# A change to a kernel

A Trainium2 kernel in Tile for eight cores. Each change is traced through the code before it is run; then its result is given, and at the end why.

## The inputs

From the reference program:

~~~python
D_MODEL = 2048
BATCH = 1
SEQ = 512
DEPTH = 1
D_MIX = D_MODEL
M_WIDTH = D_MIX // 2
M_HEADS = 4
M_HEAD_V = M_WIDTH // M_HEADS
M_HEAD_QK = M_HEAD_V // 2
M_CONV = 4
M_CHUNK = 64
S5_CH = D_MIX - M_WIDTH
S5_GROUP_CH = 16
S5_GROUPS = S5_CH // S5_GROUP_CH
S5_STATE = 64
D_FF = 5504
F_CONV = 3
EPS = 1e-6
C_XM = M_WIDTH
C_V = M_WIDTH
C_O = M_WIDTH
C_I = M_HEADS
C_F = M_HEADS
C_U = S5_CH
IN_COLS = C_XM + C_V + C_O + C_I + C_F + C_U
SPLITS = (C_XM, C_XM + C_V, C_XM + C_V + C_O, C_XM + C_V + C_O + C_I, C_XM + C_V + C_O + C_I + C_F)
kernel_name = "hybrid_mlstm_s5_convffn"
f32 = jnp.float32
_first_inputs = setup_float32
_narrow_inputs = setup_float32
~~~

The reference program's inputs, by name, type and shape, before any split over the cores:

~~~text
x: bfloat16 [1, 512, 2048]
norm_mix_g: bfloat16 [1, 2048]
w_in: bfloat16 [1, 2048, 4104]
m_conv_w: bfloat16 [1, 4, 1024]
m_conv_b: bfloat16 [1, 1024]
w_q: bfloat16 [1, 4, 256, 128]
w_k: bfloat16 [1, 4, 256, 128]
m_i_bias: bfloat16 [1, 4]
m_f_bias: bfloat16 [1, 4]
m_head_g: bfloat16 [1, 1024]
m_skip: bfloat16 [1, 1024]
s5_a_re: bfloat16 [1, 64, 64]
s5_a_im: bfloat16 [1, 64, 64]
s5_log_dt: bfloat16 [1, 64]
s5_b_re: bfloat16 [1, 64, 64, 16]
s5_b_im: bfloat16 [1, 64, 64, 16]
s5_c_re: bfloat16 [1, 64, 16, 64]
s5_c_im: bfloat16 [1, 64, 16, 64]
s5_d: bfloat16 [1, 1024]
s5_w_glu: bfloat16 [1, 1024, 1024]
s5_b_glu: bfloat16 [1, 1024]
w_out: bfloat16 [1, 2048, 2048]
norm_ffn_g: bfloat16 [1, 2048]
w_gate: bfloat16 [1, 2048, 5504]
w_val: bfloat16 [1, 2048, 5504]
f_conv_w: bfloat16 [1, 3, 5504]
f_conv_b: bfloat16 [1, 5504]
w_down: bfloat16 [1, 5504, 2048]
norm_final_g: bfloat16 [2048]
~~~

## The kernel

This version passes the check below. Parts that the changes do not touch are left out, as marked.

~~~python
import math
import concourse.bass as bass
from concourse import mybir
G8 = [list(range(8))]
AF = mybir.ActivationFunctionType
OP = mybir.AluOpType
BF = mybir.dt.bfloat16
F32 = mybir.dt.float32
I32 = mybir.dt.int32
EIGHT = ("core_a", "core_b", "hbm")
HEAD = ("core_a", "core_b")
NH = 2
TH = 256
KC = 8
NCH = TH // KC
FJ = 5
# ... lines 17 to 47 left out
def kernel(tc, ins, outs):
    nc = tc.nc
    out = outs[0]
    V, S, PL, PE, SY = nc.vector, nc.scalar, nc.gpsimd, nc.tensor, nc.sync
# ... lines 52 to 55 left out
    es = ExitStack()
    with es:
        cp = es.enter_context(tc.sbuf_pool(name="cp", bufs=1))
# ... lines 59 to 63 left out
        def T(shape, dt, name, tag=None):
            return cp.tile(shape, dt, name=name, tag=tag or name)
        def W(shape, dt, name, bufs=1):
            return wk.tile(shape, dt, name=name, bufs=bufs)
        def L(shape, dt, name, bufs=2):
            return late[0].tile(shape, dt, name=name, bufs=bufs)
        def accum(name="A"):
            return pA.tile([128, 512], F32, name="A")
        def mix(name="M"):
            return pM.tile([128, 512], F32, name="M")
# ... lines 74 to 77 left out
        def gather(dst, src, stream, pat="R p f -> S p R f"):
            with tc.collective(replica_groups=G8, shared_outs=[dst], sems=1, stream=stream) as cc:
                (r,) = cc.sems
                inc = cc.remote_dma_broadcast_einops(dst, src, remote_sem=r, repeat=pat)
                cc.wait_inc(r, inc, acquire=[dst])
        are = T([128, 4], BF, "are")
# ... lines 84 to 89 left out
        SY.dma_start(out=xt_tok[0], in_=xv[0])
        S.dma_start(out=are[:], in_=ins["s5_a_re"][0].rearrange("(q g) p -> (g p) q", g=2))
        SY.dma_start(out=xt_tok[1], in_=xv[1])
        S.dma_start(out=aim[:], in_=ins["s5_a_im"][0].rearrange("(q g) p -> (g p) q", g=2))
        for g in range(2):
            S.dma_start(out=ldt[g * 64:g * 64 + 64, :], in_=dview[g:g + 1, :].partition_broadcast(64))
        NR = 56
        NA = 16
        NB = 27
        prmb = T([NB - NA, 128], BF, "prmb")
        prmc = T([NR - NB, 128], BF, "prmc")
# ... lines 101 to 109 left out
        wux = T([128, 16, 384], BF, "wux")
        wu = wux[:].rearrange("p k f -> p (k f)")[:, 0:2048].rearrange("p (k f) -> p k f", k=16)
        wxm = wux[:].rearrange("p k f -> p (k f)")[:, 2048:6144].rearrange("p (k f) -> p k f", k=16)
        SY.dma_start(out=prma[0:16, :], in_=ins["norm_mix_g"][0].rearrange("(k p) -> k p", p=128))
        SY.dma_start(out=wu, in_=wiv[:, :, bass.ds(own * 128 + 3080, 128)])
        SY.dma_start(out=bre[:], in_=ins["s5_b_re"][0].rearrange("(q g) p c -> (g p) q c", g=2))
        SY.dma_start(out=bim[:], in_=ins["s5_b_im"][0].rearrange("(q g) p c -> (g p) q c", g=2))
        SY.dma_start(out=cre[:], in_=ins["s5_c_re"][0].rearrange("g c p -> (g c) p"))
        SY.dma_start(out=cim[:], in_=ins["s5_c_im"][0].rearrange("g c p -> (g c) p"))
        SY.dma_start(out=wxm, in_=wiv[:, :, bass.ds(hd2 * 256, 256)])
        wv = T([128, 16, 264], BF, "wv")
        SY.dma_start(out=wv[:, :, 0:256], in_=wiv[:, :, bass.ds(hd2 * 256 + 1024, 256)])
        SY.dma_start(out=wv[:, :, 256:264], in_=wiv[:, :, 3072:3080])
        ifb = T([128, 2], BF, "ifb")
        def late_params():
            def prm(r0, n, src, w=128):
                SY.dma_start(out=prmc[r0 - NB:r0 - NB + n, 0:w], in_=src)
            prm(27, 1, ins["m_head_g"][:, :])
            prm(28, 1, ins["m_skip"][:, :])
            prm(29, 1, ins["s5_b_glu"][:, :])
            prm(30, 2, ins["norm_ffn_g"][0].rearrange("(k p) -> k p", p=128))
            for t in range(3):
                prm(32 + t * 5, 5, ins["f_conv_w"][0, t, 0:640].rearrange("(j p) -> j p", p=128))
            prm(47, 3, ins["f_conv_w"][0][:, 640:688], FR)
            prm(50, 5, ins["f_conv_b"][0, 0:640].rearrange("(j p) -> j p", p=128))
            prm(55, 1, ins["f_conv_b"][:, 640:688], FR)
        SY.dma_start(out=xt_tok[2], in_=xv[2])
        SY.dma_start(out=xt_tok[3], in_=xv[3])
        wqk = T([128, 2, 2, 128], BF, "wqk")
        for i, nm in enumerate(("w_q", "w_k")):
            SY.dma_start(out=wqk[:, i], in_=ins[nm][0, 0].rearrange("(b p) f -> p b f", b=2))
        wo = T([128, 16, 128], BF, "wo")
        SY.dma_start(out=wo[:], in_=wiv[:, :, bass.ds(own * 128 + 2048, 128)])
        wglu = T([128, 8, 128], BF, "wglu")
        SY.dma_start(out=wglu[:], in_=ins["s5_w_glu"][0].rearrange("(k p) f -> p k f", p=128))
        xown = T([128, 4, 256], BF, "xown")
        SY.dma_start(out=xown[:], in_=ins["x"][0].rearrange("(t p) d -> p t d", p=128)[:, :, bass.ds(own * 256, 256)])
        wout = T([128, 16, 256], BF, "wout")
        SY.dma_start(out=wout[:], in_=ins["w_out"][0].rearrange("(k p) f -> p k f", p=128))
        gfr = T([128, 256], BF, "gfr")
        gv = ins["w_gate"][0].rearrange("(k p) f -> p k f", p=128)
        lv = ins["w_val"][0].rearrange("(k p) f -> p k f", p=128)
        dv = ins["w_down"][0].rearrange("(r x) f -> r x f", r=8)
        wg = [T([128, 16, 256], BF, "wga"), None]
        wl = [T([128, 16, 256], BF, "wla"), None]
# ... lines 155 to 157 left out
        def hold(dma, after):
            tc.add_manual_dep(
                dma.ins, after.ins.name,
                mybir.DependencyInfo(mybir.DependencyClass.Sync, mybir.DependencyReason.SCHED_ONLY),
                reason="let the exchange go first")
# ... lines 163 to 173 stand in the diff
            hold(SY.dma_start(out=wc[0][:, :, 0:176], in_=gv[:, :, 512:688]), after)
            hold(SY.dma_start(out=wc[0][:, :, 240:416], in_=lv[:, :, 512:688]), after)
            PL.tensor_copy(wc[0][:, :, 192:240], wc[0][:, :, 368:416])
        def load_down(r0, n, tag, after):
            w = T([128, n, FJ, 256], BF, f"wd{r0}", tag)
            for i in range(n):
                wd[r0 + i] = w[:, i]
                hold(SY.dma_start(out=w[:, i], in_=dv[r0 + i, 0:640].rearrange("(j p) f -> p j f", p=128)), after)
        def load_down_r(after):
            wdr[0] = T([FR, 8, 256], BF, "wdr", "wo")
            hold(SY.dma_start(out=wdr[0][:], in_=dv[:, 640:688].rearrange("r p f -> p r f")), after)
            hold(SY.dma_start(out=gfr[:], in_=ins["norm_final_g"].rearrange("(o f) -> o f", o=1).partition_broadcast(128)), after)
        idb = T([128, 128], BF, "idb")
        PL.memset(idb[:], 1.0)
        PL.affine_select(idb[:], idb[:], pattern=[[-1, 128]], compare_op=OP.is_equal, fill=0.0, base=0, channel_multiplier=1)
        idf = T([128, 128], F32, "idf")
        PL.memset(idf[:], 1.0)
        PL.affine_select(idf[:], idf[:], pattern=[[-1, 128]], compare_op=OP.is_equal, fill=0.0, base=0, channel_multiplier=1)
        triu = T([128, 128], F32, "triu")
        PL.memset(triu[:], 1.0)
        PL.affine_select(triu[:], triu[:], pattern=[[1, 128]], compare_op=OP.is_ge, fill=0.0, base=0, channel_multiplier=-1)
        onf = T([128, 128], F32, "onf")
        V.memset(onf[:], 1.0)
        onb = T([128, 128], BF, "onb")
        V.memset(onb[:], 1.0)
# ... lines 199 to 207 left out
        PL.iota(mi[:, 0:9], pattern=[[1, 9]], base=0, channel_multiplier=0)
        PL.iota(mi[:, 9:74], pattern=[[8, 65]], base=-8, channel_multiplier=0)
        PL.dma_start(out=prmb[0:8, :], in_=ins["m_conv_w"][:, :, :].flatten().rearrange("(r p) -> r p", p=128))
        PL.dma_start(out=prmb[8:10, :], in_=ins["m_conv_b"][0].rearrange("(i p) -> i p", i=2))
        PL.dma_start(out=prmb[10:11, :], in_=ins["s5_d"][:, :])
        for i, nm in enumerate(("m_i_bias", "m_f_bias")):
            PL.dma_start(out=ifb[:, i:i + 1], in_=ins[nm][:, :].partition_broadcast(128))
        PL.memset(prmc[:], 0.0)
        pca = T([128, NA], F32, "pca")
        pcb = T([128, NB - NA], F32, "pcb")
        pcc = T([128, NR - NB], F32, "pcc")
        def params(src, dst):
            n = src.shape[0]
            pp = tps()
            PE.transpose(pp[:, 0:n], src[:], idb[0:n, 0:n])
            V.tensor_copy(dst[:], pp[:, 0:n])
        def cols(i, n, P=128):
            t, o = (pca, 0) if i < NA else (pcb, NA) if i < NB else (pcc, NB)
            return t[0:P, i - o:i - o + n]
        def col(i, P=128):
            return cols(i, 1, P)
        stat = T([128, 4, 2], F32, "stat")
# ... lines 230 to 237 stand in the diff
                    for k in range(4):
                        PE.transpose(pv[:, k, t * 128:t * 128 + 128], xt_tok[2 * h + t][:, (kk * 4 + k) * 128:(kk * 4 + k + 1) * 128], idb[:])
                for k in range(4):
                    d = kk * 4 + k
                    if k % 2:
# ... lines 243 to 250 stand in the diff
                j1, j2 = jj[:, 0], jj[:, 1]
                S.activation(j1, xx[:, 0:1024], AF.Square, accum_out=stat[:, t, 0:1])
                V.scalar_tensor_tensor(j2, xx[:, 1024:2048], 1.0, xx[:, 1024:2048], op0=OP.mult, op1=OP.mult, accum_out=stat[:, t, 1:2])
                ms = W([128, 1], F32, "ms")
                V.tensor_tensor(ms[:], stat[:, t, 0:1], stat[:, t, 1:2], op=OP.add)
# ... lines 256 to 263 stand in the diff
        CA = T([128, KC, 2, 4, 32], BF, "CA")
        rho0 = T([128, 2, 4, NCH + 1], F32, "rho0")
        trig = T([128, 2, 4, NP], F32, "trig")
        sctx = ExitStack()
        st = sctx.enter_context(tc.sbuf_pool(name="st", bufs=1))
        Es = [st.tile([128, KC, 2, 4, 2, 16], BF, name="E")]
        V.memset(Es[0][:], 0.0)
        V.memset(Kt[:], 0.0)
        CT = st.tile([128, 2, 4, 2, 16], BF, name="CT")
        V.memset(CT[:], 0.0)
        V.memset(CA[:], 0.0)
        def X(shape, dt, name):
            return st.tile(shape, dt, name=name)
        def s5_a():
            dt_ = X([128, 4], F32, "dt_")
            S.activation(dt_[:], ldt[:], AF.Exp)
# ... lines 280 to 292 left out
            prod = T([128, 2, 4, NP], F32, "prod", "mG")
            V.tensor_tensor(prod[:, 1], bc(xt[:].unsqueeze(2), [128, 4, NP]), bc(mf[:].unsqueeze(1), [128, 4, NP]), op=OP.mult)
            V.tensor_scalar(prod[:, 0], prod[:, 1], 0.25, None, op0=OP.add)
            rnd = T([128, 2, 4, NP], F32, "rnd", "sG")
# ... lines 297 to 313 left out
            P = X([128, 2, 4, 9], F32, "P")
# ... lines 315 to 350 left out
        def s5_b(P, F):
            E = Es[0]
            def fj(r):
                return bc(F[:, r].rearrange("p q j -> p j q").unsqueeze(3), [128, KC, 4, 16])
            def bb(b):
                return bc(b[:].unsqueeze(1), [128, KC, 4, 16])
            for eng, ri, (b1, b2), op in ((V, 0, (bre, bim), OP.subtract), (PL, 1, (bim, bre), OP.add)):
                e1 = T([128, KC, 4, 16], F32, f"e1{ri}", f"hx{2 * ri}")
                e2 = T([128, KC, 4, 16], F32, f"e2{ri}", f"hx{2 * ri + 1}")
                eng.tensor_tensor(e1[:], fj(0), bb(b1), op=OP.mult)
                eng.tensor_tensor(e2[:], fj(1), bb(b2), op=OP.mult)
# ... lines 362 to 367 stand in the diff
                for j in range(4):
                    for ri in range(2):
                        PE.transpose(pv[:, j, ri, :], E[:, hh * 4 + j, ri].rearrange("p q g c -> p (q g c)"), idb[:])
                (V.tensor_copy if hh else S.copy)(ET[:, hh * 4:hh * 4 + 4], pv)
        def s5_c(P):
            E = Es[0]
            Cm = X([128, 2, 2, 64], BF, "Cm")
            for ri, c in enumerate((cre, cim)):
                S.copy(Cm[:, ri], bc(c[:].unsqueeze(1), [128, 2, 64]))
            p = tps()
            for ri in range(2):
                PE.transpose(p[:, ri * 128:ri * 128 + 128], Cm[:, ri].rearrange("p g s -> p (g s)"), idb[:])
            pcv = p[:, 0:256].rearrange("p (r q g c) -> p r q g c", r=2, q=4, g=2)
            CTc = X([128, 3, 4, 16], BF, "CTc")
            for g in range(2):
                sl = slice(64 * g, 64 * g + 64)
                V.tensor_copy(CTc[sl, 0:2], pcv[sl, :, :, g, :])
                S.copy(CT[sl, :, :, g, :], CTc[sl, 0:2])
            V.tensor_scalar(CTc[:, 2], CTc[:, 1], -1.0, None, op0=OP.mult)
            CTn = X([128, 4, 2, 16], BF, "CTn")
            S.mul(CTn[:], CT[:, 1], -1.0)
            def pw(r):
                return bc(P[:, r, :, 1:9].rearrange("p q t -> p t q").unsqueeze(3), [128, KC, 4, 16])
            def cc_(r):
                return bc(CTc[:, r].unsqueeze(1), [128, KC, 4, 16])
            CA5 = CA[:].rearrange("p t r q (g c) -> p t r q g c", g=2)
            for eng, ri, (x1, x2) in ((V, 0, (0, 1)), (PL, 1, (2, 0))):
                c1 = T([128, KC, 4, 16], F32, f"c1{ri}", f"hx{2 * ri}")
                c2 = T([128, KC, 4, 16], F32, f"c2{ri}", f"hx{2 * ri + 1}")
                eng.tensor_tensor(c1[:], pw(0), cc_(x1), op=OP.mult)
                eng.tensor_tensor(c2[:], pw(1), cc_(x2), op=OP.mult)
                for g in range(2):
                    sl = slice(64 * g, 64 * g + 64)
                    if ri == 0:
# ... lines 402 to 407 stand in the diff
                    for q in range(4):
                        PE.matmul(
                            pk[32 * q:32 * q + 32, j * 32:j * 32 + 32],
                            E[:, j, ri, q].rearrange("p g c -> p (g c)"),
                            CT[:, 0, q].rearrange("p g c -> p (g c)") if ri == 0 else CTn[:, q].rearrange("p g c -> p (g c)"),
                            start=(ri == 0), stop=(ri == 1), tile_position=(0, 32 * q),
# ... lines 414 to 421 stand in the diff
        gts = [T([128, 2, 2, 4], F32, f"gts{h}") for h in range(NH)]
        tho = [T([128, TH], BF, f"tho{h}") for h in range(NH)]
        last_mm = [None]
        def proj_u(h):
            p = accum()
            for k in range(16):
                last_mm[0] = PE.matmul(p[:, 0:TH], wu[:, k, :], xT[h][:, k, :], start=(k == 0), stop=(k == 15))
            V.tensor_tensor(uP[h][:], p[:, 0:TH].rearrange("p (k s) -> p s k", s=KC), rsr[h][:].rearrange("p (k s) -> p s k", s=KC), op=OP.mult)
        def proj_xm(h):
            p = accum()
            for i in range(2):
# ... lines 433 to 440 stand in the diff
                r = rst[:, 2 * h + t:2 * h + t + 1]
                S.mul(gts[h][:, t].rearrange("p a b -> p (a b)"), p[:, 256:264], r)
                S.mul(vv[h][:, t].rearrange("p a b -> p (a b)"), p[:, 0:256], r)
        def proj_o(h):
            p = accum()
            for k in range(16):
                PE.matmul(p[:, 0:TH], wo[:, k, :], xT[h][:, k, :], start=(k == 0), stop=(k == 15))
            to = W([128, TH], F32, "to")
            V.tensor_tensor(to[:], p[:, 0:TH], rsr[h][:], op=OP.mult)
            S.activation(tho[h][:], to[:], AF.Tanh, scale=0.5)
        zin = T([128, 2, 4, NCH + 1], F32, "zin")
        zs = [T([128, 2, 4, NCH + 1], F32, f"zs{h}") for h in range(NH)]
        yg = [T([128, TH], BF, f"yg{h}") for h in range(NH)]
        yG, mG, sG = [None] * 2, [None] * 2, [None] * 2
        def s5(h):
            t1 = W([128, 2, 4, NCH], F32, "zt1")
            t2 = W([128, 2, 4, NCH], F32, "zt2")
            pvs = [mix() for q in range(4)]
            for ri in range(2):
                for s in range(KC):
                    for q in range(4):
                        sl = slice(32 * q, 32 * q + 32)
                        PE.matmul(pvs[q][:, ri * NCH:ri * NCH + NCH], ET[sl, KC - 1 - s, ri, :], uP[h][sl, s, :],
                                  start=(s == 0), stop=(s == KC - 1), tile_position=(32 * q, 0))
            k0 = 9 + NCH * h
            for q in range(4):
                pq = pvs[q][:, 0:2 * NCH].rearrange("p (r k) -> p r k", r=2)
                for tt, cs in ((t1, 0), (t2, 1)):
                    V.tensor_tensor(tt[:, :, q, :], pq, bc(trig[:, cs, q, k0 + 1:k0 + 1 + NCH].unsqueeze(1), [128, 2, NCH]), op=OP.mult)
            V.tensor_tensor(zin[:, 0, :, 1:], t1[:, 0], t2[:, 1], op=OP.add)
            V.tensor_tensor(zin[:, 1, :, 1:], t1[:, 1], t2[:, 0], op=OP.subtract)
            if h == 0:
                V.memset(zin[:, :, :, 0:1], 0.0)
            else:
                V.tensor_copy(zin[:, :, :, 0:1], zs[h - 1][:, :, :, NCH:NCH + 1])
            V.tensor_tensor_scan(
                zs[h][:].rearrange("p r q k -> p (r q k)"), rho0[:].rearrange("p r q k -> p (r q k)"),
                zin[:].rearrange("p r q k -> p (r q k)"), 0.0, op0=OP.mult, op1=OP.add)
            z = zs[h][:, :, :, 0:NCH]
            for tt, cs in ((t1, 0), (t2, 1)):
                V.tensor_tensor(tt[:], z, bc(trig[:, cs, :, k0:k0 + NCH].unsqueeze(1), [128, 2, 4, NCH]), op=OP.mult)
# ... lines 482 to 487 stand in the diff
                PE.matmul(py[:, j * NCH:TH], Kt[:, j, :], uf[:, 0:(KC - j) * NCH], start=(j == 0), stop=False, skip_group_check=True)
            for t in range(KC):
                for ri in range(2):
                    for q in range(4):
                        PE.matmul(py[32 * q:32 * q + 32, t * NCH:t * NCH + NCH], CA[:, t, ri, q, :], sb[:, ri, q, :],
# ... lines 493 to 501 stand in the diff
                V.tensor_scalar(hb[:], col(29), 0.5, None, op0=OP.mult)
            p = accum()
            for r in range(8):
                PE.matmul(p[:, 0:TH], wglu[:, r, :], yG[h][:, r, :], start=(r == 0), stop=(r == 7))
            tg = W([128, TH], F32, "tg")
            S.activation(tg[:], p[:, 0:TH], AF.Tanh, scale=0.5, bias=hb[:])
# ... lines 508 to 524 stand in the diff
        lf = [T([128, 2], F32, f"lf{h}") for h in range(NH)]
        av = [T([128, 2], F32, f"av{h}") for h in range(NH)]
        ab = [T([128, 2], F32, f"ab{h}") for h in range(NH)]
        Am = [T([128, TH], F32, f"Am{h}") for h in range(NH)]
        LS = math.log(128.0 ** -0.5)
        def mlstm_conv(h):
            p = mix()
            for i in range(2):
                for t in range(4):
                    PE.matmul(p[:, i * TH:i * TH + TH], dgw[:, i, t, :], xms[:, i, h * TH + t:h * TH + t + TH], start=(t == 0), stop=(t == 3))
            th = W([128, 2, TH], F32, "cth")
            sx = W([128, 2, TH], F32, "csx")
            for i in range(2):
# ... lines 538 to 543 stand in the diff
                    PE.matmul(p[:, i * TH:i * TH + TH], wqk[:, i, b, :], cc2[h][:, b, :], start=(b == 0), stop=(b == 1))
            S.copy(qk[h][:].rearrange("p a b -> p (a b)"), p[:])
        def mlstm_gates(h):
            gi = W([128, 2, 2], F32, "gi")
            V.tensor_tensor(gi[:], gts[h][:, :, :, bass.ds(head, 1)].squeeze(3), bc(ifb[:].unsqueeze(1), [128, 2, 2]), op=OP.add)
            ii, ff = gi[:, :, 0], gi[:, :, 1]
            af = W([128, 2], F32, "af")
            V.scalar_tensor_tensor(af[:], ff, -1.0, ff, op0=OP.mult, op1=OP.max)
            tf = W([128, 2], F32, "tf")
            S.activation(tf[:], af[:], AF.Tanh, scale=0.5)
            S.activation(tf[:], tf[:], AF.Ln, scale=0.5, bias=half[:])
            V.scalar_tensor_tensor(lf[h][:], ff, 0.0, tf[:], op0=OP.min, op1=OP.add)
            p = mix()
            prev = [lf[g][:, t:t + 1] for g in range(h + 1) for t in range(2)]
            for t in range(2):
                n = 2 * h + t
                PE.matmul(p[:, t:t + 1], triu[:], lf[h][:, t:t + 1], start=True, stop=(n == 0))
                for m in range(n):
                    PE.matmul(p[:, t:t + 1], onf[:], prev[m], start=False, stop=(m == n - 1))
            bs = W([128, 2], F32, "bs")
# ... lines 564 to 574 stand in the diff
            Em = W([128, TH], F32, "Em")
            V.tensor_tensor(Em[:], p[:, TH:2 * TH], Am[h][:], op=OP.add)
# ... lines 577 to 589 stand in the diff
                ps = mix()
                PE.matmul(ps[:, i0:TH], qk[g][:, 1, t * 128:t * 128 + 128], qk[h][:, 0, i0:TH], start=True, stop=True)
# ... lines 592 to 608 stand in the diff
                    PE.matmul(pq[:, t:t + 1], sq[:, i, t * 128:t * 128 + 128], c256[:], start=(i == 0), stop=(i == 2))
# ... lines 610 to 620 stand in the diff
            V.tensor_scalar(skc[:], cc2[h][:].rearrange("p a b -> p (a b)")[:, bass.ds(par * TH, TH)], gsc[:, 1:2], None, op0=OP.mult)
            t1 = W([128, TH], F32, "mt1")
            V.tensor_tensor(t1[:], pn[:, bass.ds(par * TH, TH)], rr[:], op=OP.mult)
            V.scalar_tensor_tensor(t1[:], t1[:], gsc[:, 0:1], skc[:], op0=OP.mult, op1=OP.add)
            mm = T([128, TH], BF, f"mm{h}")
# ... lines 626 to 631 stand in the diff
        x1k = [None] * 4
        xG = [None] * 2
        stG = [T([128, 8, 2], F32, f"stG{h}") for h in range(NH)]
        rsF = [T([128, TH], BF, f"rsF{h}") for h in range(NH)]
        def resid_setup():
            p = tps()
            pv = p.rearrange("p (c t) -> p c t", c=2)
            for t in range(4):
                for c in range(2):
                    PE.transpose(pv[:, c, t * 128:t * 128 + 128], xown[:, t, c * 128:c * 128 + 128], idb[:])
# ... lines 642 to 653 stand in the diff
            xG[h] = T([128, 8, 2, TH], BF, f"xG{h}", f"xT{h}")
            gather(xG[h][:].rearrange("p r c t -> p r (c t)"), xm_[:].rearrange("p c t -> p (c t)"), "x")
            x1[h] = L([128, 2, TH], F32, "x1", 1)
# ... lines 657 to 662 stand in the diff
                    PE.matmul(ps[:, t:t + 1], sq[:, c, t * 128:t * 128 + 128], onb[:, 0:1], start=(c == 0), stop=(c == 1))
# ... lines 664 to 670 stand in the diff
            V.tensor_scalar(sm[:], sm[:], 1.0 / 2048, 1e-6, op0=OP.mult, op1=OP.add)
            PL.tensor_tensor(sm[:], sm[:], mhalf[:, 0:2], op=OP.pow)
            pr = mix()
            for t in range(2):
                dg = W([128, 128], F32, f"dr{t}")
                V.tensor_scalar(dg[:], idf[:], sm[:, t:t + 1], None, op0=OP.mult)
                PE.matmul(pr[:, t * 128:t * 128 + 128], onf[:], dg[:], start=True, stop=True)
            S.copy(rsF[h][:], pr[:, 0:TH])
        def resid_back(h):
            for t in range(2):
                p = mix()
                for c in range(2):
                    PE.transpose(p[:, c * 128:c * 128 + 128], x1[h][:, c, t * 128:t * 128 + 128], idf[:])
                x1k[2 * h + t] = T([128, 256], F32, f"x1k{2 * h + t}", ("cc0", "cc1", "qk0", "qk1")[2 * h + t])
                S.copy(x1k[2 * h + t][:], p[:, 0:256])
        glb = [None] * (FJ + 1)
        hG = [[None] * (FJ + 1) for h in range(NH)]
        HTAG = (("hx0", "hx1", "hx2", "hx3", "ET", "yG"), ("mG", "hx0", "hx1", "hx2", "hx3", "ET"))
        GTAG = ("zs0", "zs1", "zin", "rho0", "Am0", "Am1")
        def ffn(h, j):
            p = accum()
            P = 128 if j < FJ else FR
            if h == 0:
                glb[j] = T([128, 2 + 512], BF, f"glb{j}", GTAG[j])
                PL.memset(glb[j][:, 0:2], 0.0)
            if j < FJ:
                for n in range(2):
                    for k in range(16):
                        w = (wg, wl)[n][j // 2][:, k, (j % 2) * 128:(j % 2) * 128 + 128] if j < 4 else wc[0][:, k, n * 240:n * 240 + 128]
                        last_mm[0] = PE.matmul(p[:, n * TH:n * TH + TH], w, xG[h][:, k // 2, k % 2, :], start=(k == 0), stop=(k == 15))
                pg, pl = p[:, 0:TH], p[:, TH:2 * TH]
                wi = [col(32 + t * 5 + j) for t in range(3)]
                bi = col(50 + j)
            else:
                for k in range(16):
                    last_mm[0] = PE.matmul(p[0:112, 0:TH], wc[0][:, k, 128:240], xG[h][:, k // 2, k % 2, :], start=(k == 0), stop=(k == 15))
                vs = L([FR, TH], F32, "vs")
                S.copy(vs[:], p[64:112, 0:TH])
                pg, pl = p[0:FR, 0:TH], vs[:]
                wi = [col(47 + t, FR) for t in range(3)]
                bi = col(55, FR)
            return p, pg, pl, wi, bi, P
        def ffn_e(h, j, st):
            p, pg, pl, wi, bi, P = st
            g = glb[j]
            o = h * TH
            V.tensor_tensor(g[0:P, 2 + o:2 + o + TH], pg, rsF[h][0:P, :], op=OP.mult)
            a = L([128, TH], F32, "fa")
            S.activation(a[0:P], g[0:P, 2 + o:2 + o + TH], AF.Identity, scale=wi[2], bias=bi)
            V.scalar_tensor_tensor(a[0:P], g[0:P, 1 + o:1 + o + TH], wi[1], a[0:P], op0=OP.mult, op1=OP.add)
            V.scalar_tensor_tensor(a[0:P], g[0:P, o:o + TH], wi[0], a[0:P], op0=OP.mult, op1=OP.add)
            ge = L([128, TH], BF, "ge")
            S.activation(ge[0:P], a[0:P], AF.Gelu_apprx_tanh)
            V.tensor_tensor(ge[0:P], ge[0:P], rsF[h][0:P, :], op=OP.mult)
            hd = L([128, TH], BF, "hid", 3)
            V.tensor_tensor(hd[0:P], ge[0:P], pl, op=OP.mult)
            hG[h][j] = T([128 if j < FJ else FR, 8, TH], BF, f"hG{h}_{j}", HTAG[h][j])
            gather(hG[h][j][:], hd[0:P], "h")
        def down(t):
            h, tl = t // 2, t % 2
            p = accum()
            n = 0
            for j in range(FJ + 1):
                for r in range(8):
                    rhs = wd[r][:, j, :] if j < FJ else wdr[0][:, r, :]
                    PE.matmul(p[:, 0:256], hG[h][j][:, r, tl * 128:tl * 128 + 128], rhs, start=(n == 0), stop=(n == 8 * FJ + 7))
# ... lines 737 to 741 left out
            S.activation(jk[:], x2[:], AF.Square, accum_out=msg[:, 128:129])
# ... lines 743 to 745 left out
            sm = L([128, 1], F32, "osum")
            V.tensor_reduce(sm[:], oG[:, :, 128:129].rearrange("p r o -> p o r"), axis=mybir.AxisListType.X, op=OP.add)
            V.tensor_scalar(sm[:], sm[:], 1.0 / 2048, 1e-6, op0=OP.mult, op1=OP.add)
            PL.tensor_tensor(sm[:], sm[:], mhalf[:, 0:1], op=OP.pow)
# ... lines 750 to 812 stand in the diff
            ffn_e(1, j, ffn(1, j))
        for t in range(2, 4):
            down(t)
~~~

## The check

Each version is built for the chip and then run in the instruction-level simulator with its race detector on. The run must end, and the outputs must be finite and agree with the reference within bounds. A version can fail by a data race, a semaphore race, a deadlock, NaN or inf, wrong values, a read of memory that it has not written, or a refusal by the build. The simulator fills memory that was never written with NaN and refuses most reads of bytes that still belong to an earlier tile. Tile gives a tile its slot at its first write; tiles of one tag take their slots in the order in which the code first writes them, while other ready work may be reordered; a deadlock over slots is found when the kernel is built. The race detector takes semaphore waits and drains, with what follows from them, as order. Queue order serves between TensorE's matmuls and transposes, except in the row-tile case below; on another engine it does not order a compute instruction's write after an earlier compute instruction's read, whatever the distance. It also counts as data races, when nothing orders them, two engines on one PSUM bank and 32-partition quadrant, reads included; two matmuls from different row tiles of one tiling mode into one bank and quadrant; and two Pool instructions in which different Q7 cores both read or both write the same 16 partitions, the cores being counted from each operand's start partition. A wait on an engine's compute instruction covers its earlier compute instructions. Most reads of SBUF or PSUM bytes last written under another tensor's name are refused, padding included.

## Change 1, to the kernel above

~~~diff
--- before.py
+++ after.py
@@ -163,11 +163,11 @@
         def load_ffn_a():
             SY.dma_start(out=wg[0][:], in_=gv[:, :, 0:256])
             SY.dma_start(out=wl[0][:], in_=lv[:, :, 0:256])
-        def load_ffn_b():
+        def load_ffn_b(a0, a1):
             wg[1] = T([128, 16, 256], BF, "wgb", "xtok0")
             wl[1] = T([128, 16, 256], BF, "wlb", "xtok1")
-            SY.dma_start(out=wg[1][:], in_=gv[:, :, 256:512])
-            SY.dma_start(out=wl[1][:], in_=lv[:, :, 256:512])
+            hold(SY.dma_start(out=wg[1][:], in_=gv[:, :, 256:512]), a0)
+            hold(SY.dma_start(out=wl[1][:], in_=lv[:, :, 256:512]), a1)
         def load_ffn_c(after):
             wc[0] = T([128, 16, 416], BF, "wgc", "wux")
             PL.memset(wc[0][:, :, 176:192], 0.0)
@@ -230,8 +230,8 @@
         rst = T([128, 4], F32, "rst")
         xT = [T([128, 16, TH], BF, f"xT{h}") for h in range(NH)]
         rsr = [T([128, TH], F32, f"rsr{h}") for h in range(NH)]
-        def norm_x(h):
-            for kk in range(4):
+        def norm_x(h, kks=range(4)):
+            for kk in kks:
                 p = pM.tile([128, 1024], BF, name="M")
                 pv = p.rearrange("p (k t) -> p k t", k=4)
                 for t in range(2):
@@ -243,8 +243,8 @@
                         S.activation(xT[h][:, d, :], pv[:, k, :], AF.Identity, scale=col(d))
                     else:
                         V.tensor_scalar(xT[h][:, d, :], pv[:, k, :], col(d), None, op0=OP.mult)
-        def stat_x(h):
-            pr = mix()
+        def stat_v(h):
+            dgs = []
             for t in (2 * h, 2 * h + 1):
                 xx = xt_tok[t]
                 jj = T([128, 2, 1024], BF, f"junk{t}", "yG")
@@ -256,8 +256,13 @@
                 V.tensor_scalar(ms[:], ms[:], 1.0 / 2048, 1e-6, op0=OP.mult, op1=OP.add)
                 PL.tensor_tensor(rst[:, t:t + 1], ms[:], mhalf[:, 0:1], op=OP.pow)
                 dg = W([128, 128], F32, f"dx{t % 2}")
-                V.tensor_scalar(dg[:], idf[:], rst[:, t:t + 1], None, op0=OP.mult)
-                PE.matmul(pr[:, (t % 2) * 128:(t % 2) * 128 + 128], onf[:], dg[:], start=True, stop=True)
+                PL.tensor_scalar(dg[:], idf[:], rst[:, t:t + 1], None, op0=OP.mult)
+                dgs.append(dg)
+            return dgs
+        def stat_p(h, dgs):
+            pr = mix()
+            for t in range(2):
+                PE.matmul(pr[:, t * 128:t * 128 + 128], onf[:], dgs[t][:], start=True, stop=True)
             S.copy(rsr[h][:], pr[:, 0:TH])
         Kt = T([128, KC, 128], BF, "Kt")
         ET = T([128, KC, 2, 128], BF, "ET")
@@ -362,6 +367,8 @@
                 for g in range(2):
                     sl = slice(64 * g, 64 * g + 64)
                     (V if g else eng).tensor_tensor(E[sl, :, ri, :, g, :], e1[sl], e2[sl], op=op)
+        def s5_bt():
+            E = Es[0]
             for hh in range(2):
                 p = tps()
                 pv = p.rearrange("p (j r s) -> p j r s", j=4, r=2)
@@ -402,6 +409,9 @@
                         V.tensor_tensor(CA5[sl, :, 0, :, g, :], c1[sl], c2[sl], op=OP.subtract)
                     else:
                         (V if g else PL).tensor_tensor(CA5[sl, :, 1, :, g, :], c1[sl], c2[sl], op=OP.subtract)
+            return CTn
+        def s5_k(CTn):
+            E = Es[0]
             pk = mix()
             for j in range(KC):
                 for ri in range(2):
@@ -414,8 +424,11 @@
                         )
             for q in range(4):
                 sl = slice(32 * q, 32 * q + 32)
-                V.tensor_copy(Kt[sl, :, sl], pk[sl, 0:256].rearrange("p (j c) -> p j c", j=KC))
+                (V.tensor_copy if q % 2 else S.copy)(Kt[sl, :, sl], pk[sl, 0:256].rearrange("p (j c) -> p j c", j=KC))
         uP = [T([128, KC, NCH], BF, f"uP{h}") for h in range(NH)]
+        def params_late():
+            params(prmc, pcc)
+            V.tensor_scalar(gsc[:], cols(27, 2), 0.5, None, op0=OP.mult)
         xms = T([128, 2, 3 + 512], BF, "xms")
         V.memset(xms[:, :, 0:3], 0.0)
         vv = [T([128, 2, 2, 128], BF, f"vv{h}") for h in range(NH)]
@@ -433,8 +446,8 @@
                 for k in range(16):
                     PE.matmul(p[:, i * TH:i * TH + TH], wxm[:, k, i * 128:i * 128 + 128], xT[h][:, k, :], start=(k == 0), stop=(k == 15))
             V.tensor_tensor(xms[:, :, 3 + TH * h:3 + TH * h + TH], p[:].rearrange("p (i t) -> p i t", i=2), bc(rsr[h][:].unsqueeze(1), [128, 2, TH]), op=OP.mult)
-        def proj_v(h):
-            for t in range(2):
+        def proj_v(h, ts=range(2)):
+            for t in ts:
                 p = accum()
                 for k in range(16):
                     last_mm[0] = PE.matmul(p[:, 0:264], xT[h][:, k, t * 128:t * 128 + 128], wv[:, k, :], start=(k == 0), stop=(k == 15))
@@ -482,6 +495,8 @@
             sb = W([128, 2, 4, NCH], BF, "sb")
             V.tensor_tensor(sb[:, 0], t1[:, 0], t2[:, 1], op=OP.subtract)
             V.tensor_tensor(sb[:, 1], t1[:, 1], t2[:, 0], op=OP.add)
+            return sb
+        def s5_y(h, sb):
             py = accum()
             uf = uP[h][:].rearrange("p s k -> p (s k)")
             for j in range(KC):
@@ -493,9 +508,10 @@
                                   start=False, stop=(t == KC - 1 and ri == 1), tile_position=(0, 32 * q), skip_group_check=True)
             y2 = W([128, TH], F32, "y2")
             V.scalar_tensor_tensor(y2[:], uf, col(26), py[:, 0:TH], op0=OP.mult, op1=OP.add)
-            S.activation(yg[h][:], y2[:], AF.Gelu_apprx_tanh)
+            yi = S.activation(yg[h][:], y2[:], AF.Gelu_apprx_tanh)
             yG[h] = T([128, 8, TH], BF, f"yG{h}", "yG")
             gather(yG[h][:], yg[h][:], "y")
+            return yi
         hb = T([128, 1], F32, "hb")
         def glu(h):
             if h == 0:
@@ -508,17 +524,18 @@
             yh = W([128, TH], F32, "yh")
             V.tensor_scalar(yh[:], yg[h][:], 0.5, None, op0=OP.mult)
             sm = T([128, TH], BF, f"sm{h}")
-            V.scalar_tensor_tensor(sm[:].rearrange("p (k s) -> p s k", s=KC), tg[:].rearrange("p (s k) -> p s k", s=KC), 1.0,
+            si = V.scalar_tensor_tensor(sm[:].rearrange("p (k s) -> p s k", s=KC), tg[:].rearrange("p (s k) -> p s k", s=KC), 1.0,
                                    yh[:].rearrange("p (s k) -> p s k", s=KC), op0=OP.add, op1=OP.mult)
             sG[h] = T([128, 8, TH], BF, f"sG{h}", "sG")
             gather(sG[h][:], sm[:], "s")
+            return si
         dgw = T([128, 2, 4, 128], BF, "dgw")
         hcb = T([128, 2], F32, "hcb")
         gsc = T([128, 2], F32, "gsc")
         def mlstm_setup():
             for i in range(2):
                 for t in range(4):
-                    V.tensor_scalar(dgw[:, i, t, :], idb[:], col(16 + 2 * t + i), None, op0=OP.mult)
+                    PL.tensor_scalar(dgw[:, i, t, :], idb[:], col(16 + 2 * t + i), None, op0=OP.mult)
             V.tensor_scalar(hcb[:], cols(24, 2), 0.5, None, op0=OP.mult)
         cc2 = [T([128, 2, TH], BF, f"cc{h}") for h in range(NH)]
         qk = [T([128, 2, TH], BF, f"qk{h}") for h in range(NH)]
@@ -538,6 +555,7 @@
                 S.activation(th[:, i], p[:, i * TH:i * TH + TH], AF.Tanh, scale=0.5, bias=hcb[:, i:i + 1])
                 S.activation(sx[:, i], p[:, i * TH:i * TH + TH], AF.Identity, scale=0.5, bias=hcb[:, i:i + 1])
             V.scalar_tensor_tensor(cc2[h][:], th[:], 1.0, sx[:], op0=OP.add, op1=OP.mult)
+        def mlstm_qk(h):
             p = mix()
             for i in range(2):
                 for b in range(2):
@@ -564,11 +582,17 @@
             V.tensor_copy(bs[:], p[:, 0:2])
             V.tensor_tensor(av[h][:], ii, bs[:], op=OP.subtract)
             V.tensor_scalar(ab[h][:], av[h][:], LS, None, op0=OP.add)
-            p = mix()
+            dgs = {}
             for n, src in enumerate((av[h], bs)):
                 for t in range(2):
-                    dg = W([128, 128], F32, f"dg{n}{t}")
-                    V.tensor_scalar(dg[:], idf[:], src[:, t:t + 1], None, op0=OP.mult)
+                    dgs[n, t] = W([128, 128], F32, f"dg{n}{t}")
+                    (V if n else PL).tensor_scalar(dgs[n, t][:], idf[:], src[:, t:t + 1], None, op0=OP.mult)
+            return dgs
+        def mlstm_gates2(h, dgs):
+            p = mix()
+            for n in range(2):
+                for t in range(2):
+                    dg = dgs[n, t]
                     PE.matmul(p[:, n * TH + t * 128:n * TH + t * 128 + 128], onf[:], dg[:], start=True, stop=True)
             init = 0.0 if h == 0 else Am[h - 1][:, TH - 1:TH]
             V.tensor_tensor_scan(Am[h][:], zer[:], p[:, 0:TH], init, op0=OP.max, op1=OP.max)
@@ -577,13 +601,12 @@
             S.activation(Em[:], Em[:], AF.Exp, scale=-1.0)
             return Em
         def mlstm_attn(h, Em):
-            pn, pd = mix(), mix()
             njt = 2 * h + 2
             prs = []
             for jt in range(njt):
                 g, t = jt // 2, jt % 2
                 i0 = max(0, jt * 128 - h * TH)
-                w = W([128, TH], BF, "wexp")
+                w = W([128, TH], BF, "wexp", 2)
                 S.activation(w[:, i0:TH], Am[h][:, i0:TH], AF.Exp, scale=-1.0, bias=ab[g][:, t:t + 1])
                 if g == h:
                     PL.affine_select(w[:, i0:i0 + 128], w[:, i0:i0 + 128], pattern=[[1, 128]], compare_op=OP.is_ge, fill=0.0, base=0, channel_multiplier=-1)
@@ -592,17 +615,21 @@
                 st_ = wk.tile([128, TH], BF, name="sT", bufs=4)
                 V.tensor_tensor(st_[:, i0:TH], ps[:, i0:TH], w[:, i0:TH], op=OP.mult)
                 prs.append((st_, g, t, i0))
+                if jt % 2:
+                    yield
+            pd, pn = mix(), mix()
+            for n, (st_, g, t, i0) in enumerate(prs):
+                PE.matmul(pd[:, i0:TH], onb[:], st_[:, i0:TH], start=(n == 0), stop=(n == njt - 1), skip_group_check=True)
             for vt in range(2):
                 for n, (st_, g, t, i0) in enumerate(prs):
                     PE.matmul(pn[:, vt * TH + i0:vt * TH + TH], vv[g][:, t, vt, :], st_[:, i0:TH], start=(n == 0), stop=(n == njt - 1), skip_group_check=True)
-            for n, (st_, g, t, i0) in enumerate(prs):
-                PE.matmul(pd[:, i0:TH], onb[:], st_[:, i0:TH], start=(n == 0), stop=(n == njt - 1), skip_group_check=True)
             D = W([128, TH], F32, "D")
             S.activation(D[:], pd[:, 0:TH], AF.Abs)
             V.tensor_tensor(D[:], D[:], Em[:], op=OP.max)
             sq = W([128, 3, TH], BF, "sq")
             S.activation(sq[:, 0:2].rearrange("p a b -> p (a b)"), pn[:], AF.Square)
             S.activation(sq[:, 2], D[:], AF.Square, scale=math.sqrt(2e-6))
+            yield
             pq = mix()
             for t in range(2):
                 for i in range(3):
@@ -610,11 +637,15 @@
             rs = W([128, 2], F32, "rs")
             V.tensor_scalar(rs[:], pq[:, 0:2], 1e-37, None, op0=OP.max)
             PL.tensor_tensor(rs[:], rs[:], mhalf[:, 0:2], op=OP.pow)
-            pr = mix()
+            dgs = []
             for t in range(2):
                 dg = W([128, 128], F32, f"dr{t}")
                 V.tensor_scalar(dg[:], idf[:], rs[:, t:t + 1], None, op0=OP.mult)
-                PE.matmul(pr[:, t * 128:t * 128 + 128], onf[:], dg[:], start=True, stop=True)
+                dgs.append(dg)
+            yield
+            pr = mix()
+            for t in range(2):
+                PE.matmul(pr[:, t * 128:t * 128 + 128], onf[:], dgs[t][:], start=True, stop=True)
             rr = W([128, TH], F32, "rrep")
             S.copy(rr[:], pr[:, 0:TH])
             skc = W([128, TH], F32, "skc")
@@ -626,6 +657,7 @@
             V.scalar_tensor_tensor(mm[:], tho[h][:], 1.0, t1[:], op0=OP.add, op1=OP.mult)
             mG[h] = T([128, 8, TH], BF, f"mG{h}", "mG")
             gather(mG[h][:], mm[:], "m")
+            yield
         xres = T([128, 2, 512], BF, "xres")
         xrg = T([128, 2, 512], BF, "xrg")
         x1 = [None] * 2
@@ -642,12 +674,17 @@
             S.copy(xres[:], pv)
             for c in range(2):
                 V.tensor_scalar(xrg[:, c, :], xres[:, c, :], col(30 + c), None, op0=OP.mult)
+        pouts = [None] * 2
+        def outp_m(h):
+            p = pouts[h] = accum()
+            for c in range(2):
+                for k in range(8):
+                    PE.matmul(p[:, c * TH:c * TH + TH], wout[:, k, c * 128:c * 128 + 128], mG[h][:, k, :], start=(k == 0 and c == 0), stop=False, skip_group_check=True)
         def outp(h):
-            p = accum()
+            p = pouts[h]
             for c in range(2):
-                for k in range(16):
-                    src = mG[h] if k < 8 else sG[h]
-                    PE.matmul(p[:, c * TH:c * TH + TH], wout[:, k, c * 128:c * 128 + 128], src[:, k % 8, :], start=(k == 0), stop=(k == 15))
+                for k in range(8, 16):
+                    PE.matmul(p[:, c * TH:c * TH + TH], wout[:, k, c * 128:c * 128 + 128], sG[h][:, k % 8, :], start=False, stop=(k == 15), skip_group_check=True)
             xm_ = T([128, 2, TH], BF, f"xmsg{h}")
             for c in range(2):
                 V.scalar_tensor_tensor(xm_[:, c], p[:, c * TH:c * TH + TH], col(30 + c), xrg[:, c, h * TH:h * TH + TH], op0=OP.mult, op1=OP.add)
@@ -657,6 +694,8 @@
             V.tensor_tensor(x1[h][:], p[:].rearrange("p (c t) -> p c t", c=2), xres[:, :, h * TH:h * TH + TH], op=OP.add)
             sq = W([128, 2, TH], BF, "xsq")
             sqi = S.activation(sq[:], x1[h][:], AF.Square)
+            return sqi, sq
+        def outp_t(h, sq):
             ps = mix()
             for t in range(2):
                 for c in range(2):
@@ -664,7 +703,6 @@
             ss = T([128, 2], F32, f"ss{h}")
             V.tensor_copy(ss[:], ps[:, 0:2])
             gather(stG[h][:], ss[:], "t")
-            return sqi
         def outp_b(h):
             sm = W([128, 2], F32, "ssum")
             V.tensor_reduce(sm[:], stG[h][:].rearrange("p r t -> p t r"), axis=mybir.AxisListType.X, op=OP.add)
@@ -750,63 +788,90 @@
             ot = T([128, 8, 256], BF, f"ot{t}", "sG")
             V.tensor_scalar(ot[:], oG[:, :, 0:128].bitcast(BF), sm[:], None, op0=OP.mult)
             SY.dma_start(out=out[0, t * 128:t * 128 + 128, :], in_=ot[:].rearrange("p r f -> p (r f)"))
+        es.enter_context(tc.manual_schedule(engines={mybir.EngineType.PE}))
         P_, F_ = s5_a()
         params(prma, pca)
         norm_x(0)
-        stat_x(0)
+        dx0 = stat_v(0)
         s5_b(P_, F_)
         proj_u(0)
-        with tc.issue_after(last_mm[0].ins):
-            params(prmb, pcb)
+        stat_p(0, dx0)
+        params(prmb, pcb)
         mlstm_setup()
         proj_xm(0)
         late_params()
-        s5_c(P_)
+        s5_bt()
+        proj_v(0, [0])
+        sb0 = s5(0)
+        mlstm_conv(0)
+        CTn = s5_c(P_)
+        proj_v(0, [1])
+        g0 = mlstm_gates(0)
+        mlstm_qk(0)
+        s5_k(CTn)
+        proj_o(0)
+        load_ffn_a()
+        E0 = mlstm_gates2(0, g0)
+        yi0 = s5_y(0, sb0)
+        dx1 = stat_v(1)
+        norm_x(1, [0, 1])
+        at0 = mlstm_attn(0, E0)
+        next(at0)
+        norm_x(1, [2, 3])
+        next(at0)
         sctx.close()
         late[0] = es.enter_context(tc.sbuf_pool(name="lt", bufs=1, reuse_waits="tile"))
-        mlstm_conv(0)
-        proj_v(0)
-        E0 = mlstm_gates(0)
-        norm_x(1)
-        stat_x(1)
-        with tc.issue_after(last_mm[0].ins):
-            params(prmc, pcc)
-        V.tensor_scalar(gsc[:], cols(27, 2), 0.5, None, op0=OP.mult)
-        s5(0)
-        load_ffn_a()
-        load_ffn_b()
-        proj_o(0)
-        mlstm_attn(0, E0)
+        stat_p(1, dx1)
         proj_u(1)
-        s5(1)
+        next(at0)
+        params_late()
         proj_xm(1)
-        glu(0)
+        next(at0)
+        si0 = glu(0)
+        load_ffn_b(yi0, si0)
+        resid_setup()
+        proj_v(1, [0])
+        outp_m(0)
+        proj_v(1, [1])
+        go0, sq0 = outp(0)
+        sb1 = s5(1)
+        proj_o(1)
+        outp_t(0, sq0)
         mlstm_conv(1)
-        resid_setup()
-        proj_v(1)
-        E1 = mlstm_gates(1)
-        go0 = outp(0)
-        proj_o(1)
+        g1 = mlstm_gates(1)
+        yi1 = s5_y(1, sb1)
+        mlstm_qk(1)
         load_ffn_c(go0)
         load_down(6, 2, "CA", go0)
         load_down(0, 3, "wv", go0)
         load_down_r(go0)
-        mlstm_attn(1, E1)
+        E1 = mlstm_gates2(1, g1)
+        at1 = mlstm_attn(1, E1)
+        next(at1)
+        st = ffn(0, 0)
+        outp_b(0)
+        next(at1)
         glu(1)
-        st = ffn(0, 0)
-        with tc.issue_after(last_mm[0].ins):
-            outp_b(0)
+        next(at1)
         ffn_e(0, 0, st)
+        st = ffn(0, 1)
+        next(at1)
+        ffn_e(0, 1, st)
+        next(at1)
         resid_back(0)
-        go1 = outp(1)
+        ffn_e(0, 2, ffn(0, 2))
+        outp_m(1)
+        go1, sq1 = outp(1)
+        st = ffn(0, 3)
+        outp_t(1, sq1)
+        ffn_e(0, 3, st)
         load_down(3, 3, "wout", go1)
         resid_back(1)
-        for j in range(1, FJ + 1):
-            ffn_e(0, j, ffn(0, j))
-        st = ffn(1, 0)
-        with tc.issue_after(last_mm[0].ins):
-            outp_b(1)
-        ffn_e(1, 0, st)
+        st = ffn(0, 4)
+        outp_b(1)
+        ffn_e(0, 4, st)
+        ffn_e(0, 5, ffn(0, 5))
+        ffn_e(1, 0, ffn(1, 0))
         for t in range(2):
             down(t)
         for j in range(1, FJ + 1):
~~~

### Trace

1. The hunks in diff order.
 - `load_ffn_b(a0, a1)`: two SY loads gain `hold` edges; tags `xtok0` and `xtok1`.
 - `norm_x(h, kks)`: the loop over kk can be split.
 - `stat_x` becomes `stat_v` (statistics, `dg` now on Pool) and `stat_p` (PE matmuls, write of `rsr[h]`).
 - `s5_b` loses its transposes to `s5_bt` (writes `ET`); `s5_c` loses its matmuls to `s5_k(CTn)`, whose PSUM copies alternate ScalarE and VectorE.
 - `params_late` takes `pcc` and `gsc`; `proj_v` gains `ts`.
 - `s5` returns `sb`; `s5_y` does the rest and returns `yi`; `glu` returns `si`.
 - `mlstm_setup` writes `dgw` on Pool; `mlstm_qk` and `mlstm_gates2` are split off.
 - `mlstm_attn` becomes a generator, `wexp` gets 2 slots, `pd`/`pn` are written after the scores.
 - `outp_m` and `outp` share one bank; `outp_t` is split off.
 - The driver is reordered, and `manual_schedule` fixes the PE order.

2. `load_ffn_b(yi0, si0)`. Are both handles set? `yi0 = s5_y(0, sb0)` and `si0 = glu(0)` both precede the call. The tags `xtok0` and `xtok1` belong by name to the tiles of `xt_tok`, last read by `norm_x` and `stat_v`. The new waits only delay the loads, and `wg[1]` is first needed at `ffn(0, 2)`, when j // 2 = 1. No loop of waits shows here.

3. `norm_x`. For h = 1 the calls give kk 0, 1 and then 2, 3, so d runs 0 to 15 once, all before `proj_u(1)`. For h = 0 the default covers everything before `proj_u(0)`. Closed.

4. `stat_v`. `PL.tensor_scalar(dg[:], idf[:], rst[:, t:t + 1], ...)` has all operands in SBUF, so the Trainium skill's ban on GpSimd in PSUM is respected. `idf` and `rst` were written by Pool from partition 0, so each core reads only its own 16 partitions. `dx0` and `dx1` have one slot each: `stat_v(1)` writes them again after the matmuls of `stat_p(0)`, a dependency that Tile tracks. Closed.

5. `stat_p`. `S.copy(rsr[h][:], pr[:, 0:TH])` is the write of `rsr[h]`. Who reads it, and is every reader later in the code? The readers printed are `proj_u`, `proj_xm` and `proj_o`.
 - h = 1: `stat_p(1, dx1)`, `proj_u(1)`, `proj_xm(1)`, `proj_o(1)`. The write is first.
 - h = 0: the driver reads `dx0 = stat_v(0)`, `s5_b(P_, F_)`, `proj_u(0)`, `stat_p(0, dx0)`. The body of `proj_u` ends with `V.tensor_tensor(uP[h][:], p[:, 0:TH]..., rsr[h][:].rearrange(...), op=OP.mult)`, with no deferral: it is traced during the call. So the 256 columns of `rsr[0]` are named as an input before `stat_p(0, dx0)` has been called.

6. Can another line have written `rsr0` earlier? It is made by `T([128, TH], F32, f"rsr{h}")`, with its own name as tag, in a pool with bufs=1. The printed lines hold one write only, in `stat_p`. In the old driver `stat_x(0)` stood before `s5_b` and `proj_u(0)`, and contained that write; now the split has moved it below the read. Could the scheduler move the write ahead? The dependency is taken from trace order: a read followed by a write of one tile is write-after-read, which pushes the copy after the multiply. Under `manual_schedule` the PE order also puts the matmuls of `stat_p(0)` after those of `proj_u(0)`. Nothing supplies the bytes. Also, Tile gives a slot at the first write, so at this read the tile has no written slot at all. The finding is a read of never-written memory feeding `uP[0]`.

7. The parameters: `mlstm_setup` uses `col(16..)` after `params(prmb, pcb)`, and `PL.tensor_scalar(dgw...)` has SBUF operands. `params_late` runs before `glu(0)` (col 29), `resid_setup` (col 30) and the fourth `next(at0)`, which reads `gsc`. These orders hold.

8. S5. `s5_bt` writes `ET` before `s5(0)`. `s5_k` reads `E`, `CT` and `CTn` before `sctx.close()`, and writes `Kt` before `s5_y(0)`, which also follows `s5_c`'s `CA`. In `s5_k`, q even goes to ScalarE and q odd to VectorE on different quadrants of one bank, which the Trainium skill's PSUM page allows at the same time. `sb` has one slot and `s5(1)` follows `s5_y(0)`.

9. The generator. With h = 0, njt = 2: one yield in the loop, then three, four in all, and four `next(at0)` calls; the last sets `mG[0]` before `outp_m(0)`. With h = 1, njt = 4: two in the loop plus three is five, and five `next(at1)` calls precede `outp_m(1)`. `sT` has four slots for at most four live tiles. `dr0`/`dr1` are shared with `outp_b`, but `outp_b(0)` falls before the fourth `next(at1)` and `outp_b(1)` after the fifth. `pn` stays live past `pq` and `pr`; `s5` already holds four `mix` tiles at once, so the pool suffices.

10. `outp_m` and `outp`. `start=(k == 0 and c == 0)` clears the bits of the whole bank once; for c = 1, k = 0 the bits of columns 256 to 511 are clear, so that matmul overwrites, as the PSUM page of the Trainium skill describes. `outp` then adds k 8 to 15. Between them `proj_v(1, [1])` takes another A slot; the pool's size is on a line left out, but a second slot is all that this needs. The sums are right.

11. Forecast. Everything else examined closes, while step 5 is certain on every schedule: `proj_u(0)` consumes `rsr[0]` before any instruction writes it. It should surface as a read of unwritten memory, at tracing or at the first simulated read, ahead of any NaN in an output. A refusal by the builder or a slot deadlock is the weaker alternative label for the same fault.

Verdict before the run: it reads memory that it has not written, or goes out of bounds (chance of passing: 3 in 100).

### Result

The version deadlocked.

~~~text
concourse.bass_interp.DeadlockException: Deadlock detected!
Tile wgc_1447 (needed by I-1448, InstMemset from kernel.py::173) is waiting for a slot of tag 'wux' of pool 'cp' (bufs=1); all of that tag's slots are held by wux_131.
Tile glb3_1787 (needed by I-1788, InstMemset from kernel.py::733) is waiting for a slot of tag 'rho0' of pool 'cp' (bufs=1); all of that tag's slots are held by rho0_201.
Tile junk2_881 (needed by I-882, InstActivation from kernel.py::252) is waiting for a slot of tag 'yG' of pool 'cp' (bufs=1); all of that tag's slots are held by yG0_875.
Tile glb2_1692 (needed by I-1693, InstMemset from kernel.py::733) is waiting for a slot of tag 'zin' of pool 'cp' (bufs=1); all of that tag's slots are held by zin_222.
Tile glb4_1862 (needed by I-1863, InstMemset from kernel.py::733) is waiting for a slot of tag 'Am0' of pool 'cp' (bufs=1); all of that tag's slots are held by Am0_241.
If the tiles on a line above must be live at the same time, raise bufs= for their tag or give some of them another tag.
Core 0, ins I-885, InstTensorTensor from kernel.py::255 deadlocked waiting for instruction I-882, InstActivation from kernel.py::252 to complete in instruction I-885
Core 0, ins I-885, InstTensorTensor from kernel.py::255 deadlocked waiting for instruction I-883, InstTensorScalarPtr from kernel.py::253 to complete in instruction I-885
Core 0, ins I-886, InstTensorScalarPtr from kernel.py::256 deadlocked waiting for instruction I-885, InstTensorTensor from kernel.py::255 to complete in instruction I-886
Core 0, ins I-887, InstTensorTensor from kernel.py::257 deadlocked waiting for instruction I-886, InstTensorScalarPtr from kernel.py::256 to complete in instruction I-887
Core 0, ins I-889, InstTensorScalarPtr from kernel.py::259 deadlocked waiting for instruction I-887, InstTensorTensor from kernel.py::257 to complete in instruction I-889
[cut]
~~~

## Trying a fix

`junk2_881`, first written by I-882 in `stat_v(1)`, waits for tag `yG`, held by `yG0_875`. The change traces `yi0 = s5_y(0, sb0)` before `dx1 = stat_v(1)`, so `yG0` takes the only slot first and keeps it until `glu(0)` reads it. `manual_schedule` places the `glu(0)` matmuls behind those of `stat_p(1, dx1)`, which need `dx1`, hence I-885 and I-882. The loop closes; the `wux`, `zin`, `rho0` and `Am0` lines name users queued behind it. The message is cut. A repair can give the junk tiles their turn first: moving `stat_v(1)` above `s5_y(0)` keeps the PE order and adds no tag. Separately, `proj_u(0)` reads `rsr[0]` before `stat_p(0, dx0)` writes it, as step 5 found; swapping the two calls mends that.

~~~diff
--- before.py
+++ after.py
@@ -795,6 +795,6 @@
         dx0 = stat_v(0)
         s5_b(P_, F_)
+        stat_p(0, dx0)
         proj_u(0)
-        stat_p(0, dx0)
         params(prmb, pcb)
         mlstm_setup()
@@ -813,6 +813,6 @@
         load_ffn_a()
         E0 = mlstm_gates2(0, g0)
+        dx1 = stat_v(1)
         yi0 = s5_y(0, sb0)
-        dx1 = stat_v(1)
         norm_x(1, [0, 1])
         at0 = mlstm_attn(0, E0)
~~~

Tag `yG` now passes through `junk0` to `junk3`, `yG0`, `yG1` and `hG0_5`; `yG0` and `yG1` are released by work earlier in the PE order. `dx0` and `dx1` are free again once `stat_p(0)` has run, and `rsr[0]` is written before its first reader. No tile or byte is added. The remaining risk is another fault that the deadlock hid, such as the size of the A pool on a left-out line or a race; neither shows in the printed code. Chance of passing: 81 in 100.

The patched version passed the check.

The run confirms that the two moves together pass the check; neither was tested alone, and the patched version was not run on a chip. The patch cures the faults and keeps the splits. It fixes two orders: the gather into `yG0` waits for the writes of the junk tiles in `stat_v(1)`, and the matmuls of `proj_u(0)` stand behind those of `stat_p(0, dx0)`. The junk tiles have no reader on PE; ScalarE and VectorE work releases them. A separate tag for `jj` is another place to mend the slot cycle, at the price of space.

## Why change 1 failed

The rule that decides the case comes from the check's text: tiles of one tag are first written in the order in which the code writes them. With one slot, each tile also waits for the last use of the tile before it, and `manual_schedule` keeps PE from taking that last use early. In the passing kernel `stat_x(1)` stood before `s5(0)`, and `stat_x(0)` before `proj_u(0)`; those places protected both orders.

On a chip. The build stops while the instructions are being ordered, so no program exists and nothing reaches a chip.

The trace in hindsight. Step 4 is where it went wrong. It checked `dg`'s engine and slots in `stat_v` but passed over `jj = T([128, 2, 1024], BF, f"junk{t}", "yG")`, as if a context line kept its old safety after its call had moved. Set beside `yG[h] = T([128, 8, TH], BF, f"yG{h}", "yG")` and the driver, it gave the order junk0, junk1, yG0, junk2.

Step 11's "Everything else examined closes" repeats that miss. It also called a slot deadlock another label for the fault of step 5; it is a separate cycle, and it is the one that the message reports. Step 5 is a sound reading of the code, but no run shows its outcome: the build stopped at the cycle first, and the patched version has both moves.

To carry over. When a driver is reordered and PE is put under `manual_schedule`, list each shared tag's tiles in their new first-write order, and check that no use of the tile whose slot is needed, on PE or on an engine that waits for PE, stands behind work that needs the next tile. Check too that each tile's first write still comes before its first read in the code.
